# A change to a kernel

A Trainium2 kernel in raw Bass. Each change is traced through the code before it is run; then its result is given, and at the end why.

## The inputs

From the reference program:

~~~python
D_MODEL = 1024
BATCH = 1
SEQ = 256
DEPTH = 1
CTX_LEN = 256
GRID_W = 64
D_FOURIER = D_MODEL // 2
FOURIER_GROUPS = 4
FOURIER_GROUP_DIM = D_FOURIER // FOURIER_GROUPS
D_REC = D_MODEL - D_FOURIER
REC_HEADS = 4
REC_HEAD_DIM = D_REC // REC_HEADS
CHUNK = 64
SUB_CHUNK = 16
N_EXPERTS = 16
EC_CAPACITY_FACTOR = 2
D_EXPERT = 2816
NORM_EPS = 1e-6
D_IN = D_FOURIER + 5 * D_REC
N_ADA = 6
HEAD_DIM = 64
N_ATTN_HEADS = (D_MODEL // 2) // HEAD_DIM
ATTN_WIDTH = N_ATTN_HEADS * HEAD_DIM
MOBA_BLOCK = 256
MOBA_TOPK = 3
Q_CHUNK = 128
SGU_WIDTH = D_MODEL // 2
N_SGU_GROUPS = 8
SGU_GROUP_DIM = SGU_WIDTH // N_SGU_GROUPS
SGU_CHUNK = 128
D_FF = 4 * D_MODEL
N_MOD = 6
IN_WIDTH = 3 * ATTN_WIDTH + 2 * SGU_WIDTH + 2 * D_MODEL
EPS = 1e-6
_first_inputs = second_inputs
_narrow_inputs = second_inputs
DEPTH_3 = 2
N_ATT_HEADS = 8
ATT_WIDTH = N_ATT_HEADS * HEAD_DIM
N_CONV_GROUPS = 8
CONV_WIDTH = 512
MIX_WIDTH = ATT_WIDTH + CONV_WIDTH
IN_COLS = 4 * ATT_WIDTH + 4 * CONV_WIDTH
def setup_inputs(seed=0):
    out = dict(first_inputs(seed))
    for name, value in second_inputs(seed + 1).items():
        if name != "x":
            out[name + "_2"] = value
    for name, value in third_inputs(seed + 2).items():
        if name != "x":
            out[name + "_3"] = value
    return out
def setup_inputs(seed=0):
    import zlib
    import numpy as np
    out = dict(_drawn_inputs(seed))
    spreads = {}
    factors = {'ctx': 2.885,
     'c_ctx': 3.389,
     'g_mix': 4.074,
     'lb_logits': 3.625,
     'g_rec': 7.449,
     'g_ffn': 3.747,
     'b_ada_3': 8.0,
     'pre_norm_g_3': 7.95,
     'rel_bias_3': 8.0,
     'post_norm_g_3': 8.0}
    for name, (base, spread) in spreads.items():
        noise = np.random.default_rng([zlib.crc32(name.encode()), seed]).standard_normal(out[name].shape)
        drawn = base * np.exp(spread * noise) if base else spread * noise
        out[name] = jnp.asarray(drawn.astype(out[name].dtype))
    for name, factor in factors.items():
        out[name] = (out[name] * factor).astype(out[name].dtype)
    return out
~~~

## The kernel

This version passes the check below. Parts that the changes do not touch are left out, as marked.

~~~python
from contextlib import ExitStack
import numpy as np
import concourse.bass as bass
from concourse import mybir
F32 = mybir.dt.float32
F32R = mybir.dt.float32r
I32 = mybir.dt.int32
ALU = mybir.AluOpType
ACT = mybir.ActivationFunctionType
AX_X = mybir.AxisListType.X
P = 128
T = 256
NT = T // P
D = 1024
KD = D // P
EPS = 1e-6
HEADS = 4
EXPERTS = 16
SLOTS = 2 * T // EXPERTS
F_EXP = 2816
CG = 4
FJ = F_EXP // CG
FC = F_EXP // P
ATT = 8
# ... lines 25 to 27 left out
WCOL = 384
UNIT = KD * WCOL
RING = 4
HI = 4
ADA_PASS = 3072
ADA_J = ADA_PASS // CG
EXP_UNITS = 24
LEVELS = 8
# ... lines 36 to 46 left out
CCOL = {}
# ... lines 48 to 52 left out
def constants():
    out = np.zeros((P, NCONST), np.float32)
    def put(name, a):
        at, k = CCOL[name]
# ... lines 57 to 82 left out
    count = sum(((n <= w // 2) & (n % d == 0)).astype(int) for w, d in ((128, 1), (512, 4), (2048, 16)))
    offsets = np.zeros((33, 512), np.float32)
# ... lines 85 to 91 stand in the diff
TAIL = 1
UCOL = T + 2
class Plan:
# ... lines 95 to 109 stand in the diff
        self.blocks += 1
# ... lines 111 to 137 stand in the diff
                it["bank"] = it["b"] % 4
                it["free"] = it["b"] - 3
            if len(units) == 1:
                for it, bank in zip(items[1:], spare):
                    it["bank"] = bank
                    it["free"] = 0
            for it in [it for it in items if "s" in it]:
                for j in range(2 if inside else 1):
                    self.splits[it["s"] + j]["done"] = it["done"]
            units.append(dict(u=u, c0=n * P, w=k * P, items=items))
            after(len(units) - 1)
            n += k
        return units
# ... lines 151 to 153 left out
def out_by(units, n):
    return 1 + max(it["b"] for g in units for it in g["items"]
                   if "flip" not in it and it["n"] <= n < it["n"] + (2 if it["turned"] else 1))
def flipped_by(units, name):
# ... lines 158 to 177 stand in the diff
        w = min(WCOL, D - c0)
        u = plan.unit(2)
        ns = range(c0 // P, (c0 + w) // P)
        proj2.append(dict(u=u, c0=c0, w=w, items=[
            plan.block(u, n == ns[-1] and s == 1, n=n, col=n * P - c0, src=s) for s in (0, 1) for n in ns]))
    out2 = plan.dense(D, lambda n: ["merged"])
    ff1 = plan.dense(FF, lambda n: ["lat"], spare=(6, 7))
    ff2 = []
    for c0 in range(0, D, WCOL):
# ... lines 187 to 189 left out
        at = []
# ... lines 191 to 198 left out
        ff2.append(dict(us=us, c0=c0, w=w, at=at, items=[it for it, _ in at[-1]]))
    in3, out3 = [], []
    for _ in range(LAYERS3):
# ... lines 202 to 205 left out
    ctx = ExitStack()
    with ctx:
        sems = {}
        def S(name):
# ... lines 210 to 221 stand in the diff
        const = sb("const", [P, NCONST])
        conds = sb("conds", [P, KD, 32])
        rows = sb("rows", [P, 2, ADA_J // 2])
        mod = sb("mod", [P, 6, 24])
        modc = sb("modc", [P, 24])
        scl = sb("scl", [P, 8, 8])
        rs = sb("rs", [P, HEADS * T])
        small = sb("small", [P, 64])
# ... lines 230 to 237 stand in the diff
                    return part[:]
# ... lines 239 to 244 left out
        ps = ctx.enter_context(nc.psum_tensor("ps", [P, 8, 512], F32))
        def ar(at, *shape):
            n = 1
            for s in shape:
                n *= s
            a = arena[:, at:at + n]
            if len(shape) == 2:
                a = a.rearrange("p (a b) -> p a b", a=shape[0])
            if len(shape) == 3:
                a = a.rearrange("p (a b c) -> p a b c", a=shape[0], b=shape[1])
            return a
        def C(name):
            at, k = CCOL[name]
            return const[:, at:at + k]
        ident, ones = C("ident"), C("ones")
        def V(name, n=0, k=1):
            return vec[:, VCOL[name] + n:VCOL[name] + n + k]
        K1 = 1024
# ... lines 263 to 294 left out
        SIL = ar(16 * K1, 2, FJ // 2)
        HID = ar(17 * K1, FJ)
        HIDT = ar(18 * K1, FC, SLOTS)
        YE = ar(19 * K1, 256)
# ... lines 299 to 315 stand in the diff
        UA = ar(9 * K1, 4, T)
# ... lines 317 to 324 left out
        WS = ar(20 * K1, ATT, P)
# ... lines 326 to 350 left out
        SUM2 = rs[:, 768:768 + T]
# ... lines 352 to 362 stand in the diff
                return a.rearrange("p (a b c) -> p a b c", a=shape[0], b=shape[1])
            return a
# ... lines 365 to 370 left out
        block = ctx.enter_context(nc.Block())
# ... lines 372 to 380 stand in the diff
                for kc in which:
                    u = ada[p][kc]
                    load(u, slot(u, ADA_PASS), w[kc * P:(kc + 1) * P, h * ADA_PASS:(h + 1) * ADA_PASS])
# ... lines 384 to 388 left out
            sp.dma_start(X[:], inp["xT"]).then_inc(S("x_in"), 16)
            sp.dma_start(vec[:], inp["vec"]).then_inc(S("vec_in"), 16)
            sp.dma_start(const[:, 0:2 * P], inp["const"][:, 0:2 * P]).then_inc(S("small_in"), 16)
            sp.dma_start(CTX, inp["ctxT"]).then_inc(S("x_in"), 16)
# ... lines 393 to 427 stand in the diff
            for g in proj2:
                dst = slot(g["u"], 2, 4, g["w"])
# ... lines 430 to 440 left out
            for c in range(0, KD, 2):
                sp.wait_ge(S("x_final"), c + 2)
                sp.dma_start(out[:, c:c + 2, :], X[:, c:c + 2, :]).then_inc(S("stored"), 16)
            sp.wait_ge(S("stored"), 16 * KD // 2)
# ... lines 445 to 465 stand in the diff
                    pe.wait_ge(S("mod_ready"), p)
                pick = ident.rearrange("p (j c) -> p j c", j=CG)[:, :, 0:4]
                for q in range(6):
                    m = pe.matmul(ps[:, 4, 16 * q:16 * q + 16], rows[:, q // 3, P * (q % 3):P * (q % 3) + P], pick,
                                  start=True, stop=True, skip_group_check=True)
                count(m, "turned")
            def parts(hi, lo, x_hi, x_lo):
                return (hi, x_hi), (lo, x_hi), (hi, x_lo)
            def k_outer(g, lo, src, first, ready, each):
# ... lines 475 to 478 left out
                for k in range(KD):
                    pe.wait_ge(S(ready), first + k + 1)
# ... lines 481 to 489 left out
            def flip(it, ready):
                pe.wait_ge(S("evacuated"), max(it["free"], ready))
# ... lines 492 to 494 left out
            def dense_blocks(units, src, first, after=lambda i: None, ready="x_split", each=lambda k, i: None):
                for gi, g in enumerate(units):
# ... lines 497 to 505 left out
                    for it in g["items"]:
# ... lines 507 to 510 left out
                        pe.wait_ge(S("w_split"), it["s"] + (2 if it["turned"] else 1))
# ... lines 512 to 533 left out
            def dense(units):
                for _ in dense_blocks(units, lambda it: (X_HI, X_LO), split_input()):
                    pass
# ... lines 537 to 578 left out
            lat = split_input()
            split_input()
            def in1_src(it):
                if it["src"] == "lat":
# ... lines 583 to 604 stand in the diff
                        p, kc = todo.pop(0)
                        ada_unit(p, kc)
                        if kc == KD - 1:
                            turn(p)
            pe.wait_ge(S("const_in"), 16)
            for t in range(NT):
                for g in range(HEADS):
# ... lines 612 to 618 stand in the diff
# ... lines 619 to 636 left out
            for n in range(LEVELS):
# ... lines 638 to 667 left out
                if n >= 6:
# ... lines 669 to 672 left out
                    for g in range(4):
                        for t in range(NT):
# ... lines 675 to 681 stand in the diff
# ... lines 682 to 693 left out
            for t in range(NT):
# ... lines 695 to 701 stand in the diff
# ... lines 702 to 720 left out
            pe.wait_ge(S("sel"), 1)
            pe.wait_ge(S("h_tok"), 4)
            for c in range(KD):
                if c >= 4:
                    pe.wait_ge(S("xs_out"), c - 3)
                for t in range(NT):
# ... lines 727 to 734 stand in the diff
# ... lines 735 to 737 left out
                for i in range(2):
                    for t in range(NT):
# ... lines 740 to 746 stand in the diff
            with pe.Fori(0, EXPERTS) as e:
# ... lines 748 to 772 stand in the diff
# ... lines 773 to 778 left out
            rest = raised_dense(in2, True)
# ... lines 780 to 840 left out
            for g in proj2:
                unit_ready(g["u"])
                w = slot(g["u"], 2, 4, g["w"])
                for it in g["items"]:
                    pe.wait_ge(S("evacuated"), it["b"] - 3)
                    pe.wait_ge(S("sgu_read" if it["src"] == 0 else "sgo"), 1)
# ... lines 847 to 873 left out
        def _(act):
            made = {}
            def link(ins, name):
                made[name] = made.get(name, 0) + 1
                ins.then_inc(S(name), 1)
                act.wait_ge(S(name), made[name])
            def mark(ins, name):
# ... lines 881 to 887 stand in the diff
            split_next = [0]
            def high_parts(end, group_end="end"):
# ... lines 890 to 896 stand in the diff
                                        ACT.Copy), "w_high")
                    split_next[0] += 1
            group = ["out1"]
            def evacuate(it, dst, func=ACT.Copy, scale=1.0):
                if "s" in it:
                    high_parts(it["s"] + HI, group[0])
                act.wait_ge(S(it["done"][0]), it["done"][1])
                src = ps[:, it["b"] % 4, 0:T]
# ... lines 905 to 955 left out
            act.activation(conds[:, :, 0:4].rearrange("p k c -> p c k"),
                           vec[:, 0:32].rearrange("p (c k) -> p c k", c=4), ACT.Silu).then_inc(S("conds_ready"), 1)
# ... lines 958 to 960 left out
# ... lines 961 to 972 stand in the diff
            done = 0
            for g in in1:
                for it in g["items"]:
                    n, lat = it["n"], it["src"] == "lat"
# ... lines 977 to 982 left out
                    elif n < 20:
# ... lines 984 to 1012 stand in the diff
# ... lines 1013 to 1023 left out
# ... lines 1024 to 1030 stand in the diff
            for g in range(EXPERTS // 2):
# ... lines 1032 to 1052 stand in the diff
                raise_x(S_IN2, c, "x_new", c + 1)
            roots(True, in2)
            def flip_out(it):
                act.wait_ge(S(it["done"][0]), it["done"][1])
# ... lines 1057 to 1174 left out
        def _(dve):
            made = {}
            def link(ins, name="dve_step"):
                made[name] = made.get(name, 0) + 1
                ins.then_inc(S(name), 1)
                dve.wait_ge(S(name), made[name])
            def waits(name, n):
                dve.wait_ge(S(name), n)
# ... lines 1183 to 1223 left out
            def split(x, c, k=1):
                link(dve.tensor_copy(X_HI[:, c:c + k, :], x[:, c:c + k, :]))
                low(x, X_HI, X_LO, c, k)
# ... lines 1227 to 1244 left out
            def mod_in(p):
                waits("turned", p + 1)
                bias = [V("b_ada", 0, 24), V("b_ada", 24, 24), V("b_ada_2", 0, 24), V("b_ada_2", 24, 24),
                        V("b_ada_3", 0, 24), V("b_ada_3", 24, 24)][p]
                v = ps[:, 4, 0:96].rearrange("p (q j c) -> p j q c", q=6, j=CG)
                bias = bias.rearrange("p (j q) -> p j q", j=CG)
                if p == 0:
                    link(tt(modc[:, :].rearrange("p (j q) -> p j q", j=CG), v[:, :, :, 1], bias, ALU.add))
                link(tt(mod[:, p, :].rearrange("p (j q) -> p j q", j=CG), v[:, :, :, (0, 0, 2, 2, 3, 3)[p]], bias,
                        ALU.add), "mod_ready")
            x_squares = [0]
            def mark(ins, name):
                made[name] = made.get(name, 0) + 1
                ins.then_inc(S(name), 1)
# ... lines 1259 to 1282 left out
            def raised_shift(shift):
                link(dve.tensor_copy(shx[:, :, 0:1], shift.unsqueeze(2)))
                link(ts(shx[:, :, 1:2], shift.unsqueeze(2), 0.125, None, ALU.mult))
                link(dve.tensor_copy(U_HI[:, :, T:UCOL], shx))
                link(tt(U_LO[:, :, T:UCOL], shx, U_HI[:, :, T:UCOL].bitcast(F32), ALU.subtract))
# ... lines 1288 to 1309 left out
            def scale_rows(it):
                waits(*it["done"])
# ... lines 1312 to 1337 left out
            link(tt(small[:, 8:16], lg[:, 8:16], small[:, 32:40], ALU.subtract), "lb_sub")
# ... lines 1339 to 1346 stand in the diff
            link(tt(small[:, 0:8], small[:, 16:24], small[:, 40:48], ALU.mult))
# ... lines 1348 to 1356 left out
            low_parts(starts["in1"] + 3)
# ... lines 1358 to 1366 stand in the diff
                link(ts(FG[:, g, :], FG[:, g, :], small[:, 8 + g:9 + g], small[:, g:g + 1], ALU.mult, ALU.add))
            link(ts(KG, FG, -1.0, 1.0, ALU.mult, ALU.add))
# ... lines 1369 to 1375 stand in the diff
                base = 2 * (n % 2)
# ... lines 1377 to 1390 left out
            for n in range(LEVELS):
# ... lines 1392 to 1405 left out
                if n < LEVELS - 1:
# ... lines 1407 to 1414 stand in the diff
            group[0] = "in2"
# ... lines 1416 to 1453 left out
                link(dve.match_replace(work, small[0:16, 0:8], work, -1.0))
# ... lines 1455 to 1461 stand in the diff
                link(tt(SEL[:, t, :, :], POST[:, t, :].unsqueeze(2).broadcast_to([P, EXPERTS, SLOTS]),
# ... lines 1463 to 1475 stand in the diff
                waits("scattered", e + 2)
                tt(moe, moe, ps[:, 4:8, :], ALU.add).then_inc(S("acc_done"), 1)
                waits("acc_done", e + 2)
            group[0] = "out2"
            for c in range(KD):
# ... lines 1481 to 1498 stand in the diff
                if i < KD:
# ... lines 1500 to 1505 left out
            for c in range(1, KD):
                if c > 1:
                    waits("sum1", c - 1)
# ... lines 1509 to 1514 stand in the diff
# ... lines 1515 to 1676 left out
        def _(pool):
            made = {}
            def link(ins, name="pool_step"):
                made[name] = made.get(name, 0) + 1
                ins.then_inc(S(name), 1)
                pool.wait_ge(S(name), made[name])
# ... lines 1683 to 1703 left out
            pool.wait_ge(S("sel"), 1)
            gate_selection(pool, 1)
            pool.wait_ge(S("xs_out"), KD)
# ... lines 1707 to 1713 stand in the diff
# ... lines 1714 to 1740 left out
    scratch = nc.dram_tensor("bias_rows", (ATT, 129 * 512), F32).ap()
# ... lines 1742 to 1745 left out
~~~

## The check

Each version is built for the chip and then run in the instruction-level simulator with its race detector on. The run must end, and the outputs must be finite and agree with the reference within bounds. A version can fail by a data race, a semaphore race, a deadlock, NaN or inf, wrong values, a read of memory that it has not written, or a refusal by the build. The simulator fills memory that was never written with NaN and refuses most reads of bytes that still belong to an earlier tile.

## Change 1, to the kernel above

~~~diff
--- before.py
+++ after.py
@@ -85,7 +85,13 @@
     offsets[bucket, np.arange(off.size)] = 1.0
     offsets[32, :off.size] = np.where(count > 0, np.log(np.maximum(count, 1)), NEG)
     return out, offsets
-BROW_EVERY = 3
+SLOTS_ALL = 8
+CYCLE = (2, 3, 1, 0)
+EXP_CYCLE = (6, 7, 4) + CYCLE + (5,)
+IN1_ADA = [0, 2, 2, 1, 2, 2, 3, 3, 5]
+DVE_ADA = [(1, k) for k in range(KD)] + [(2, k) for k in range(KD)] + [(3, k) for k in range(4)]
+BROW_AT, SUM1_AT, TURN1_AT, SUM2_AT = 4, 16, 18, 27
+ADA_COND = (0, 0, 2, 2, 3, 3)
 QKV = 10
 FLIP_AT = 13
 FIRST_HEAD = 6
@@ -95,15 +101,27 @@
     def __init__(self):
         self.n = 0
         self.ready = {}
-        self.fill = [0] * RING
+        self.fill = [0] * SLOTS_ALL
+        self.last = [None] * SLOTS_ALL
+        self.before = {}
+        self.where = {}
+        self.used = {}
+        self.counts = {"unit_used": 0, "ada_used": 0}
+        self.turn = 0
         self.blocks = 0
         self.inner = 0
         self.splits = []
-    def unit(self, dmas=1):
+    def unit(self, dmas=1, by="unit_used", at=None):
         u = self.n
         self.n += 1
-        self.fill[u % RING] += 16 * dmas
-        self.ready[u] = self.fill[u % RING]
+        if at is None:
+            at = CYCLE[self.turn % RING]
+            self.turn += 1
+        self.where[u], self.before[u], self.last[at] = at, self.last[at], u
+        self.fill[at] += 16 * dmas
+        self.ready[u] = self.fill[at]
+        self.counts[by] += 1
+        self.used[u] = by, self.counts[by]
         return u
     def block(self, u, last, **kw):
         b = self.blocks
@@ -111,27 +129,27 @@
         return dict(u=u, b=b, last=last, done=self.step(u, last), **kw)
     def step(self, u, last):
         if last:
-            return "unit_used", u + 1
+            return self.used[u]
         self.inner += 1
         return "block_done", self.inner
     def split(self, u, col, w, done=None):
         self.splits.append(dict(u=u, col=col, w=w, done=done))
         return len(self.splits) - 1
-    def dense(self, cols, kinds, turned=(), after=lambda i: None, flips=(), spare=()):
+    def dense(self, cols, kinds, turned=(), after=lambda i: None, flips=(), spare=(), at=lambda i: None):
         units = []
         n = 0
         while n < cols // P:
             inside = any(a <= n < b for a, b in turned)
             end = min([cols // P] + [a for a, _ in turned if a > n])
             k = 2 if inside else min(WCOL // P, end - n)
-            u = self.unit()
+            u = self.unit(at=at(len(units)))
             todo = [(n, which) for which in kinds(n)] if inside else \
                 [e for i in range(n, n + k)
                  for e in [(i, which) for which in kinds(i)] + [(name, t) for m, name in flips if m == i for t in range(NT)]]
-            at = [self.split(u, i * P, k * P) for i in range(k)]
-            assert not inside or at[0] % 2 == 0
+            parts = [self.split(u, i * P, k * P) for i in range(k)]
+            assert not inside or parts[0] % 2 == 0
             items = [self.block(u, i == len(todo) - 1, flip=m, t=which) if isinstance(m, str) else
-                     self.block(u, i == len(todo) - 1, n=m, turned=inside, src=which, col=(m - n) * P, s=at[m - n])
+                     self.block(u, i == len(todo) - 1, n=m, turned=inside, src=which, col=(m - n) * P, s=parts[m - n])
                      for i, (m, which) in enumerate(todo)]
             assert "flip" not in items[-1]
             for it in items:
@@ -158,20 +176,26 @@
     return 1 + max(it["b"] for g in units for it in g["items"] if it.get("flip") == name)
 def build(nc, inp, scratch, out):
     plan = Plan()
-    ada = [[plan.unit() for _ in range(KD)]]
-    ada.append([])
+    ada = [{k: plan.unit() for k in range(KD)}, {}, {}, {}, {}, {}]
+    todo = list(DVE_ADA)
     def ada_after(i):
-        if i < KD:
-            ada[1].append(plan.unit())
-    in1 = plan.dense(3072, lambda n: ["lat", "ctx"] if 8 <= n < 20 else ["lat"], [(8, 12)], ada_after)
-    assert len(ada[1]) == KD
-    ada += [[plan.unit() for _ in range(KD)] for _ in range(2)]
+        for _ in range(IN1_ADA[i]):
+            p, k = todo.pop(0)
+            ada[p][k] = plan.unit(by="ada_used", at=2 + (len(DVE_ADA) - len(todo) - 1) % 2)
+    in1 = plan.dense(3072, lambda n: ["lat", "ctx"] if 8 <= n < 20 else ["lat"], [(8, 12)], ada_after,
+                     at=lambda i: i % 2)
+    assert not todo
+    for p in (3, 4):
+        for k in range(KD):
+            if k not in ada[p]:
+                ada[p][k] = plan.unit()
     out1 = plan.dense(D, lambda n: ["cat"])
-    ada += [[plan.unit() for _ in range(KD)] for _ in range(2)]
-    exp0 = plan.n
-    for _ in range(EXPERTS * EXP_UNITS):
-        plan.unit()
-    assert EXP_UNITS % RING == 0
+    for k in range(KD):
+        ada[5][k] = plan.unit()
+    exp0, pe0 = plan.n, plan.counts["unit_used"]
+    for i in range(EXPERTS * EXP_UNITS):
+        plan.unit(at=EXP_CYCLE[i % SLOTS_ALL])
+    assert EXP_UNITS % SLOTS_ALL == 0
     in2 = plan.dense(4608, lambda n: ["lat"], flips=[(FLIP_AT, "v"), (21, "vs")], spare=(6, 7))
     proj2 = []
     for c0 in range(0, D, WCOL):
@@ -210,12 +234,14 @@
             if name not in sems:
                 sems[name] = ctx.enter_context(nc.semaphore(name))
             return sems[name]
-        w_ready = [S(f"w_ready{i}") for i in range(RING)]
+        w_ready = [S(f"w_ready{i}") for i in range(SLOTS_ALL)]
         def sb(name, shape, dt=F32):
             return ctx.enter_context(nc.sbuf_tensor(name, shape, dt))[:]
         with nc.sbuf_tensor("ring", [P, RING, UNIT], F32) as ring_t:
             ring = ring_t[:]
         ring_lo = sb("ring_lo", [P, RING, UNIT], F32R)
+        with nc.sbuf_tensor("w_hi_raw", [P, HI * KD * P], F32) as w_raw_t:
+            w_raw = w_raw_t[:]
         w_hi = sb("w_hi", [P, HI, KD, P], F32R)
         X = sb("X", [P, KD, T])
         vec = sb("vec", [P, NVEC])
@@ -230,8 +256,9 @@
         WR = sb("WR", [P, KD, EXPERTS])
         cols = sb("cols", [P, 8, KD])
         shx = sb("shx", [P, KD, 2])
-        TMP = sb("TMP", [P, 3, UCOL])
-        VF = sb("VF", [P, 4, T])
+        tail = sb("tail", [P, 776 + 1024])
+        TMP = tail[:, 0:3 * UCOL].rearrange("p (a b) -> p a b", a=3)
+        VF = tail[:, 776:776 + 1024].rearrange("p (a b) -> p a b", a=4)
         def arena_parts(name, at, n):
             with nc.sbuf_tensor(name + "_before", [P, at], F32):
                 with nc.sbuf_tensor(name, [P, n], F32R) as part:
@@ -299,17 +326,18 @@
         XCUR = ar(19 * K1 + 256, KD, SLOTS)
         PGCUR = ar(19 * K1 + 512, T)
         MOE = ar(2 * K1, KD, T)
-        AFFT = ar(21 * K1, T)
-        WORK = ar(21 * K1 + 256, T)
-        MASK = ar(21 * K1 + 512, T)
-        POS = ar(21 * K1 + 768, T)
-        AFF = ar(22 * K1, NT, EXPERTS)
-        POST = ar(22 * K1 + 32, NT, EXPERTS)
-        ONE = ar(22 * K1 + 256, T)
-        RELB = ar(23 * K1, ATT, P)
+        WORK = ar(256, T)
+        MASK = ar(512, T)
+        POS = ar(768, T)
+        AFF = rs[:, 512:544].rearrange("p (t e) -> p t e", t=NT)
+        POST = rs[:, 544:576].rearrange("p (t e) -> p t e", t=NT)
+        ONE = rs[:, 576:832]
         OFFS = ar(24 * K1, 512)
         REL = ar(22 * K1, ATT)
-        BROW = ar(25 * K1, 2, 512)
+        BROW = ar(25 * K1, 512)
+        ACC = (ar(0, 2 * ADA_J), tail[:, 0:2 * ADA_J])
+        SLOT = [ring[:, i, :] for i in range(RING)] + \
+            [w_raw[:, 0:UNIT], ar(4 * K1, UNIT), ar(20 * K1, UNIT), ar(23 * K1, UNIT)]
         QA2 = ar(2 * K1, 4, T)
         KA2 = ar(3 * K1, 4, T)
         VA = ar(23 * K1 + 8, NT, 512)
@@ -352,11 +380,11 @@
         S_IN2, S_FF1, S_IN3, GF2_IN2, GF2_IN3, MIX_COL = 0, 1, 2, 4, 5, 6
         def col(i, c):
             return cols[:, i, c:c + 1]
-        def slot(u, *shape, of=ring):
+        def slot(u, *shape, of=None):
             n = 1
             for s in shape:
                 n *= s
-            a = of[:, u % RING, 0:n]
+            a = SLOT[plan.where[u]][:, 0:n] if of is None else of[:, plan.where[u], 0:n]
             if len(shape) == 2:
                 return a.rearrange("p (a b) -> p a b", a=shape[0])
             if len(shape) == 3:
@@ -372,9 +400,10 @@
         @block.sync
         def _(sp):
             def load(u, dst, src):
-                if u >= RING:
-                    sp.wait_ge(S("unit_used"), u - RING + 1)
-                sp.dma_start(dst, src).then_inc(w_ready[u % RING], 16)
+                if plan.before[u] is not None:
+                    name, n = plan.used[plan.before[u]]
+                    sp.wait_ge(S(name), n)
+                sp.dma_start(dst, src).then_inc(w_ready[plan.where[u]], 16)
             def load_ada(p, which=range(KD)):
                 w, h = [(inp["w_ada"][0], 0), (inp["w_ada"][0], 1), (inp["w_ada_2"][0], 0),
                         (inp["w_ada_2"][0], 1), (inp["w_ada_3"][0], 0), (inp["w_ada_3"][1], 0)][p]
@@ -393,35 +422,42 @@
             sp.dma_start(REL[0:33, :], inp["rel"]).then_inc(S("rel_in"), 16)
             sp.dma_start(OFFS[0:33, :], inp["offsets"]).then_inc(S("rel_in"), 16)
             load_ada(0)
+            dve_ada = iter(DVE_ADA)
             def after_in1(i):
-                if i < KD:
-                    load_ada(1, [i])
+                for _ in range(IN1_ADA[i]):
+                    p, k = next(dve_ada)
+                    load_ada(p, [k])
                 if i == 2:
                     sp.dma_start(const[:, 2 * P:], inp["const"][:, 2 * P:]).then_inc(S("const_in"), 16)
                     sp.dma_start(WF, inp["w_fourier"][0].rearrange("g c d -> c g d")).then_inc(S("late_in"), 16)
                     sp.dma_start(WR[:], inp["w_router"][0].rearrange("(k p) e -> p k e", p=P)).then_inc(S("late_in"), 16)
             load_dense(in1, inp["w_in"][0], after_in1)
-            for p in (2, 3):
-                load_ada(p)
+            load_ada(3, range(4, KD))
+            load_ada(4)
             load_dense(out1, inp["w_out"][0])
-            for p in (4, 5):
-                load_ada(p)
+            load_ada(5, range(1))
             gate = inp["w_exp_gate"].rearrange("a e (k p) f -> (a e) p k f", p=P)
             up = inp["w_exp_up"].rearrange("a e (k p) f -> (a e) p k f", p=P)
             down = inp["w_exp_down"].rearrange("a e (p c) d -> (a e) p (c d)", p=P)
-            with sp.Fori(0, EXPERTS) as e:
-                for k in range(EXP_UNITS):
-                    sp.wait_ge(S("unit_used"), e * EXP_UNITS + (exp0 + k - RING + 1))
-                    s = (exp0 + k) % RING
-                    if k < 16:
-                        src = (gate if k < 8 else up)[e, :, k % 8, :]
-                        dst = ring[:, s, 0:F_EXP]
-                    else:
-                        c0 = 3 * (k - 16)
-                        c1 = min(c0 + 3, FC)
-                        src = down[e, :, c0 * D:c1 * D]
-                        dst = ring[:, s, 0:(c1 - c0) * D]
-                    sp.dma_start(dst, src).then_inc(w_ready[s], 16)
+            def load_expert(i):
+                e, k = divmod(i, EXP_UNITS)
+                if k < 16:
+                    load(exp0 + i, slot(exp0 + i, F_EXP), (gate if k < 8 else up)[e, :, k % 8, :])
+                else:
+                    c0 = 3 * (k - 16)
+                    c1 = min(c0 + 3, FC)
+                    load(exp0 + i, slot(exp0 + i, (c1 - c0) * D), down[e, :, c0 * D:c1 * D])
+            sp.wait_ge(S(plan.used[out1[0]["u"]][0]), plan.used[out1[0]["u"]][1])
+            sp.wait_ge(S("bias_stored"), 16 * ATT)
+            load_expert(0)
+            load_expert(1)
+            load_ada(5, range(1, KD))
+            sp.wait_ge(S(plan.used[out1[-1]["u"]][0]), plan.used[out1[-1]["u"]][1])
+            for i in range(2, 7):
+                load_expert(i)
+            sp.wait_ge(S("xs"), KD)
+            for i in range(7, EXPERTS * EXP_UNITS):
+                load_expert(i)
             load_dense(in2, inp["w_in_2"][0])
             pa = inp["w_proj_attn_2"][0].rearrange("(k p) n -> p k n", p=P)
             pb = inp["w_proj_sgu_2"][0].rearrange("(k p) n -> p k n", p=P)
@@ -445,21 +481,32 @@
         @block.tensor
         def _(pe):
             def unit_ready(u):
-                pe.wait_ge(w_ready[u % RING], plan.ready[u])
+                pe.wait_ge(w_ready[plan.where[u]], plan.ready[u])
             def count(ins, name):
                 ins.then_inc(S(name), 1)
             def ada_unit(p, kc):
                 u = ada[p][kc]
                 unit_ready(u)
-                if kc == 0 and p > 0:
+                first = (p, kc) in ((0, 0), (4, 0), (5, 0))
+                if first and p > 0:
                     pe.wait_ge(S("rows_out"), p)
                 for i in range(2):
                     for j in range(CG):
                         at = ADA_J * j + ADA_J // 2 * i
                         m = pe.matmul(ps[32 * j:32 * j + 32, 6 + i, 0:ADA_J // 2], conds[:, kc, :],
-                                      ring[:, u % RING, at:at + ADA_J // 2], start=(kc == 0),
+                                      slot(u, ADA_PASS)[:, at:at + ADA_J // 2], start=first,
                                       stop=(kc == KD - 1), skip_group_check=True)
                 count(m, "unit_used")
+            def ada_sum(p):
+                pe.wait_ge(S("rows_out"), p)
+                pe.wait_ge(S("ada_used"), min(KD * p, len(DVE_ADA)))
+                for i in range(2):
+                    for j in range(CG):
+                        at = ADA_J * (j % 2) + ADA_J // 2 * i
+                        m = pe.matmul(ps[32 * j:32 * j + 32, 6 + i, 0:ADA_J // 2], ones[:, 0:32],
+                                      ACC[j // 2][:, at:at + ADA_J // 2], start=True, stop=(p < 3),
+                                      skip_group_check=True)
+                count(m, "ada_summed")
             def turn(p):
                 pe.wait_ge(S("rows_out"), p + 1)
                 if p > 0:
@@ -583,22 +630,22 @@
                     return X_HI, X_LO
                 pe.wait_ge(S("x_split"), 2 * KD)
                 return C_HI, C_LO
-            rest = dense_blocks(in1, in1_src, lat, lambda i: ada_unit(1, i) if i < KD else None)
             pe.wait_ge(S("mod_ready"), 1)
-            for h in range(ATT):
-                for _ in range(BROW_EVERY):
-                    next(rest)
-                pe.wait_ge(S("relb"), 1)
-                if h >= 2:
-                    pe.wait_ge(S("brow_out"), h - 1)
-                m = pe.matmul(ps[:, 4 + h % 2, 0:511], RELB[0:33, h, :], OFFS[0:33, 0:511], start=True, stop=True)
-                count(m, "brow")
-            for _ in rest:
-                pass
-            pe.wait_ge(S("brow_out"), ATT)
-            turn(1)
+            for i, _ in enumerate(dense_blocks(in1, in1_src, lat)):
+                if i == BROW_AT:
+                    pe.wait_ge(S("rel_in"), 32)
+                    m = pe.matmul(ps[0:ATT, 5, 0:511], REL[0:33, :], OFFS[0:33, 0:511], start=True, stop=True)
+                    count(m, "brow")
+                if i == SUM1_AT:
+                    ada_sum(1)
+                if i == TURN1_AT:
+                    turn(1)
+                if i == SUM2_AT:
+                    ada_sum(2)
+            turn(2)
+            ada_sum(3)
             pe.wait_ge(S("evacuated"), in1[-1]["items"][-1]["b"] + 1)
-            todo = [(2, k) for k in range(KD)] + [(3, k) for k in range(KD)]
+            todo = [(3, k) for k in range(4, KD)] + [(4, k) for k in range(KD)]
             def fill(k):
                 for _ in range(k):
                     if todo:
@@ -612,7 +659,7 @@
                     m = pe.matmul(ps[:, 2 * t + g // 2, T * (g % 2):T * (g % 2) + T], U[:, g, P * t:P * t + P],
                                   C("dft_feat"), start=True, stop=True)
             count(m, "dft_feat")
-            fill(2)
+            fill(1)
             pe.wait_ge(S("dft_out"), 1)
             for g in range(HEADS):
                 for i, w in enumerate(("dft_cos", "dft_sin")):
@@ -675,7 +722,7 @@
                             m = pe.matmul(ps[:, 5, P * g:P * g + P], KT[:, t, 4 * i + g, :], VC[:, t, P * g:P * g + P],
                                           start=(t == 0), stop=(t == 1))
                     count(m, "s0")
-                fill(2 if n < LEVELS - 1 else 0)
+                fill((1 + n % 2) if n < LEVELS - 1 else 0)
             pe.wait_ge(S("level_out"), LEVELS + 1)
             pe.wait_ge(S("s0_out"), 2)
             for h in range(HEADS):
@@ -695,7 +742,8 @@
                 m = pe.matmul(ps[:, 6 + t, :], ones, ROOTS[:, HEADS * t:HEADS * t + HEADS, :], start=True, stop=True)
             count(m, "o_spread")
             dense(out1)
-            todo += [(4, k) for k in range(KD)] + [(5, k) for k in range(KD)]
+            assert not todo
+            todo += [(5, k) for k in range(KD)]
             sum_squares()
             fill(3)
             pe.wait_ge(S("modulated"), 3 * KD)
@@ -727,8 +775,6 @@
                     m = pe.matmul(ps[:, c % 4, :], HTOK[:, t, P * c:P * c + P], SEL[:, t, :, :],
                                   start=(t == 0), stop=(t == NT - 1))
                 count(m, "xs")
-                if c % 2:
-                    fill(1)
             for t in range(NT):
                 pe.wait_ge(S(f"gated{t}"), 1)
             for g in range(EXPERTS // 2):
@@ -740,7 +786,7 @@
                         m = pe.transpose(ps[:, g % 4, T * i + P * t:T * i + P * t + P],
                                          PG[:, t, 2 * g + i, :], ident)
                 count(m, "pgt")
-            fill(16)
+            assert not todo
             pe.wait_ge(S("mod_ready"), 6)
             pe.wait_ge(S("pgt_out"), EXPERTS // 2)
             pe.sem_inc(S("scattered"), 1)
@@ -748,25 +794,25 @@
                 pe.wait_ge(S("xcur"), e + 1)
                 pe.wait_ge(S("hid_done"), e + 1)
                 for k in range(16):
-                    s = (exp0 + k) % RING
-                    pe.wait_ge(w_ready[s], e * (16 * EXP_UNITS // RING) + plan.ready[exp0 + k])
+                    s = plan.where[exp0 + k]
+                    pe.wait_ge(w_ready[s], e * (16 * EXP_UNITS // SLOTS_ALL) + plan.ready[exp0 + k])
                     for i in range(2):
                         for j in range(CG):
                             at = FJ * j + FJ // 2 * i
                             m = pe.matmul(ps[32 * j:32 * j + 32, 2 * (k // 8) + i, 0:FJ // 2], XCUR[:, k % 8, :],
-                                          ring[:, s, at:at + FJ // 2], start=(k % 8 == 0), stop=(k % 8 == 7),
+                                          SLOT[s][:, at:at + FJ // 2], start=(k % 8 == 0), stop=(k % 8 == 7),
                                           skip_group_check=True)
                     count(m, "unit_used")
                 pe.wait_ge(S("hid_t"), e + 1)
                 pe.wait_ge(S("acc_done"), e + 1)
                 for k in range(16, EXP_UNITS):
-                    s = (exp0 + k) % RING
-                    pe.wait_ge(w_ready[s], e * (16 * EXP_UNITS // RING) + plan.ready[exp0 + k])
+                    s = plan.where[exp0 + k]
+                    pe.wait_ge(w_ready[s], e * (16 * EXP_UNITS // SLOTS_ALL) + plan.ready[exp0 + k])
                     c0 = 3 * (k - 16)
                     for c in range(c0, min(c0 + 3, FC)):
                         for j in range(CG):
                             at = D * (c - c0) + T * j
-                            m = pe.matmul(ps[32 * j:32 * j + 32, 4, 0:T], HIDT[:, c, :], ring[:, s, at:at + T],
+                            m = pe.matmul(ps[32 * j:32 * j + 32, 4, 0:T], HIDT[:, c, :], SLOT[s][:, at:at + T],
                                           start=(c == 0), stop=(c == FC - 1), skip_group_check=True)
                     count(m, "unit_used")
                 pe.wait_ge(S("ye"), e + 1)
@@ -881,7 +927,8 @@
                 made[name] = made.get(name, 0) + 1
                 ins.then_inc(S(name), 1)
             def rows_out(p):
-                act.wait_ge(S("unit_used"), ada[p][-1] + 1)
+                name, n = ("ada_summed", p) if p in (1, 2) else plan.used[ada[p][KD - 1]]
+                act.wait_ge(S(name), n)
                 if p > 0:
                     act.wait_ge(S("turned"), p)
                 mark(act.activation(rows[:, :, :], ps[:, 6:8, 0:ADA_J // 2], ACT.Copy), "rows_out")
@@ -890,7 +937,7 @@
                 while split_next[0] < min(end, starts[group_end]):
                     s = split_next[0]
                     c = plan.splits[s]
-                    act.wait_ge(w_ready[c["u"] % RING], plan.ready[c["u"]])
+                    act.wait_ge(w_ready[plan.where[c["u"]]], plan.ready[c["u"]])
                     if s >= HI:
                         act.wait_ge(S(plan.splits[s - HI]["done"][0]), plan.splits[s - HI]["done"][1])
                     mark(act.activation(w_hi[:, s % HI, :, :], slot(c["u"], KD, c["w"])[:, :, c["col"]:c["col"] + P],
@@ -961,12 +1008,8 @@
             root()
             rows_out(0)
             def bias_row(h):
-                act.wait_ge(S("brow"), h + 1)
-                if h >= 2:
-                    act.wait_ge(S(f"bias_stored{h % 2}"), 16 * (h // 2))
-                link(act.activation(BROW[:, h % 2, 0:511], ps[:, 4 + h % 2, 0:511], ACT.Copy), "brow_out")
-                act.dma_start(scratch[h:h + 1, 0:P * 512].rearrange("a (q j) -> q (a j)", q=P)[:, 0:511],
-                              BROW[:, h % 2, 0:511]).then_inc(S(f"bias_stored{h % 2}"), 16)
+                act.dma_start(scratch[h:h + 1, 0:P * 512].rearrange("a (q j) -> a q j", q=P)[:, :, 0:511],
+                              BROW[h:h + 1, 0:511].unsqueeze(1).broadcast_to([1, P, 511])).then_inc(S("bias_stored"), 16)
             high_parts(starts["in1"] + 3)
             modulate(H, mod[:, 0, 0:8], rooted=True, high=X_HI)
             modulate(HC, modc[:, 0:8], src=CTX, rooted=True, high=C_HI)
@@ -984,29 +1027,34 @@
                         evacuate(it, (FG if lat else FGC)[:, n - 12, :], ACT.Sigmoid)
                     else:
                         evacuate(it, SG[:, n - 20, :], ACT.Silu)
+                    if done == BROW_AT:
+                        act.wait_ge(S("brow"), 1)
+                        link(act.activation(BROW[0:ATT, 0:511], ps[0:ATT, 5, 0:511], ACT.Copy), "brow_out")
+                    if BROW_AT < done <= BROW_AT + ATT:
+                        bias_row(done - BROW_AT - 1)
+                    if done == SUM1_AT:
+                        rows_out(1)
+                    if done == SUM2_AT:
+                        rows_out(2)
                     done += 1
-                    if done % BROW_EVERY == 0 and done <= ATT * BROW_EVERY:
-                        bias_row(done // BROW_EVERY - 1)
-            rows_out(1)
             act.wait_ge(S("dft_feat"), 1)
             mark(act.activation(ar(2 * K1, 4, 512), ps[:, 0:4, :], ACT.Copy), "dft_out")
             act.wait_ge(S("dft_tok"), 1)
             mark(act.activation(Z, ps[:, 0:4, 0:T], ACT.Copy), "z_out")
             act.wait_ge(S("fourier"), 1)
             mark(act.activation(CAT[:, 0:HEADS, :], ps[:, 0:4, 0:T], ACT.Copy), "fourier_out")
+            rows_out(3)
             for i in range(4):
                 act.wait_ge(S("kt"), i + 1)
                 k = 4 * (i % 2)
                 mark(act.activation(KT[:, i // 2, k:k + 4, :], ps[:, 5, :].rearrange("p (g d) -> p g d", g=4),
                                     ACT.Copy), "kt_out")
-                if i == 0:
-                    rows_out(2)
             for i in range(2):
                 act.wait_ge(S("s0"), i + 1)
                 mark(act.activation(S0[:, 4 * i:4 * i + 4, :], ps[:, 5, :].rearrange("p (g d) -> p g d", g=4),
                                     ACT.Copy), "s0_out")
                 if i == 0:
-                    rows_out(3)
+                    rows_out(4)
             group[0] = "in2"
             high_parts(starts["out1"] + 3)
             act.preload_act_table(ACT.Sqrt)
@@ -1024,7 +1072,7 @@
             for t in range(NT):
                 mark(act.activation(AFF[:, t, :], AFF[:, t, :], ACT.Exp, bias=small[:, 40 + t:41 + t],
                                     accum_out=small[:, 42 + t:43 + t]), "aff_exp")
-            rows_out(4)
+            rows_out(5)
             for c in range(KD):
                 act.wait_ge(S("xs"), c + 1)
                 mark(act.activation(XS[:, c, :], ps[:, c % 4, :], ACT.Copy), "xs_out")
@@ -1032,21 +1080,18 @@
                 act.wait_ge(S("pgt"), g + 1)
                 mark(act.activation(PGT[:, 2 * g:2 * g + 2, :], ps[:, g % 4, :].rearrange("p (e t) -> p e t", e=2),
                                     ACT.Copy), "pgt_out")
-            rows_out(5)
-            for i in range(2):
-                act.wait_ge(S(f"bias_stored{i}"), 16 * ATT // 2)
-            act.wait_ge(S("sel"), 1)
+            with act.Fori(0, EXPERTS) as e:
+                act.wait_ge(S("unit_used"), e * EXP_UNITS + (pe0 + 8))
+                act.wait_ge(S("hid_done"), e + 1)
+                act.activation(SIL, ps[:, 0:2, 0:FJ // 2], ACT.Silu).then_inc(S("sil"), 1)
+                act.wait_ge(S("unit_used"), e * EXP_UNITS + (pe0 + EXP_UNITS))
+                act.wait_ge(S("scattered"), e + 1)
+                act.activation(YE, ps[:, 4, 0:T], ACT.Copy).then_inc(S("ye"), 1)
+            group[0] = "out2"
+            act.wait_ge(S("unit_used"), pe0 + EXPERTS * EXP_UNITS)
             act.dma_start(WS, inp["w_sgu"]).then_inc(S("sgu_in"), 16)
             act.dma_start(GS, inp["g_sgu"]).then_inc(S("sgu_in"), 16)
             act.dma_start(BS, inp["b_sgu"]).then_inc(S("sgu_in"), 16)
-            with act.Fori(0, EXPERTS) as e:
-                act.wait_ge(S("unit_used"), e * EXP_UNITS + (exp0 + 8))
-                act.wait_ge(S("hid_done"), e + 1)
-                act.activation(SIL, ps[:, 0:2, 0:FJ // 2], ACT.Silu).then_inc(S("sil"), 1)
-                act.wait_ge(S("unit_used"), e * EXP_UNITS + (exp0 + EXP_UNITS))
-                act.wait_ge(S("scattered"), e + 1)
-                act.activation(YE, ps[:, 4, 0:T], ACT.Copy).then_inc(S("ye"), 1)
-            group[0] = "out2"
             high_parts(starts["in2"] + 3)
             act.preload_act_table(ACT.Sqrt)
             for c in range(KD):
@@ -1339,8 +1384,6 @@
             waits("x_in", 32)
             for c in range(KD):
                 square(c, X)
-            waits("rel_in", 32)
-            link(dve.tensor_copy(RELB[0:33, :, :], REL[0:33, :].unsqueeze(2).broadcast_to([33, ATT, P])), "relb")
             waits("lb_exp", 1)
             link(tt(small[:, 32:40], small[:, 16:24], small[:, 24:32], ALU.add))
             link(dve.reciprocal(small[:, 40:48], small[:, 32:40]))
@@ -1358,9 +1401,36 @@
             for parts in ((H, X_HI, X_LO), (HC, C_HI, C_LO)):
                 for c in range(KD):
                     low_modulated(c, *parts)
-            for g in in1:
-                for it in g["items"]:
+            to_add = iter(DVE_ADA)
+            def add_ada(k):
+                for _ in range(k):
+                    p, kc = next(to_add)
+                    u = ada[p][kc]
+                    waits(f"w_ready{plan.where[u]}", plan.ready[u])
+                    c = conds[:, kc, ADA_COND[p]:ADA_COND[p] + 1]
+                    if kc == 0:
+                        if p > 1:
+                            waits("ada_summed", p - 1)
+                    else:
+                        waits("ada_used", made["ada_used"])
+                    for i in range(2):
+                        w = slot(u, ADA_PASS)[:, 2 * ADA_J * i:2 * ADA_J * (i + 1)]
+                        if kc == 0:
+                            ins = ts(ACC[i], w, c, None, ALU.mult)
+                        else:
+                            ins = stt(ACC[i], w, c, ACC[i], ALU.mult, ALU.add)
+                    mark(ins, "ada_used")
+            done = 0
+            for gi, g in enumerate(in1):
+                share = IN1_ADA[gi + 1] if gi + 2 < len(in1) else (3, 2)[gi + 2 - len(in1)]
+                for i, it in enumerate(g["items"]):
                     low_parts(it["s"] + HI)
+                    n = len(g["items"])
+                    add_ada(share * (i + 1) // n - share * i // n)
+                    if done == TURN1_AT + 1:
+                        mod_in(1)
+                    done += 1
+            waits("ada_summed", 3)
             waits("evacuated", in1[-1]["items"][-1]["b"] + 1)
             link(dve.memset(AT, 0.0))
             for g in range(8):
@@ -1369,7 +1439,7 @@
             for d in range(2):
                 link(tt(QG[:, 4 * d:4 * d + 4, :], Q, FG[:, 4 * d:4 * d + 4, :], ALU.mult),
                      "qk_first" if d == 0 else "kg_ready")
-            mod_in(1)
+            mod_in(2)
             waits("const_in", 16)
             def level_out(n, level):
                 waits("level", n + 1)
@@ -1407,8 +1477,8 @@
                     o = nxt[n % 2][:, 0:4 * nb]
                     link(tt(o, pair[:, :, 0], pair[:, :, 1], ALU.mult))
                     cur = o
-                if n in (5, 7):
-                    mod_in(n // 2)
+                if n in (3, 7):
+                    mod_in(3 + n // 7)
             level_out(LEVELS, LEVELS)
             waits("fourier_out", 1)
             split(CAT, 0, HEADS)
@@ -1455,7 +1525,7 @@
             link(ts(mask, work, 0.0, None, ALU.is_lt))
             link(dve.tensor_tensor_scan(pos, one, mask, 0.0, ALU.mult, ALU.add))
             link(tt(pos, pos, mask, ALU.mult), "pos")
-            mod_in(4)
+            mod_in(5)
             waits("pos_turned", 1)
             link(dve.tensor_copy(POST, ps[:, 5, 0:32].rearrange("p (t e) -> p t e", t=NT)))
             for t in range(NT):
@@ -1463,13 +1533,12 @@
                         C("slots").unsqueeze(1).broadcast_to([P, EXPERTS, SLOTS]), ALU.is_equal),
                      "dve_step" if t == 0 else "sel")
             gate_selection(dve, 0)
-            mod_in(5)
             link(dve.memset(MOE, 0.0), "acc_done")
             dve.sem_inc(S("hid_done"), 1)
             moe = MOE.rearrange("p (j i) t -> p j (i t)", j=CG)
             with dve.Fori(0, EXPERTS - 1) as e:
                 waits("sil", e + 1)
-                waits("unit_used", e * EXP_UNITS + (exp0 + 16))
+                waits("unit_used", e * EXP_UNITS + (pe0 + 16))
                 tt(HID.rearrange("p (i f) -> p i f", i=2), SIL, ps[:, 2:4, 0:FJ // 2], ALU.mult).then_inc(S("hid_done"), 1)
                 waits("hid_done", e + 2)
                 dve.transpose(HIDT, HID.rearrange("p (q c) -> p c q", c=FC)).then_inc(S("hid_t"), 1)
@@ -1481,18 +1550,17 @@
                 link(stt(X[:, c, :], MOE[:, c, :], mod[:, 1, 16 + c:17 + c], X[:, c, :], ALU.mult, ALU.add))
             link(dve.memset(rs[:, T:UCOL], 1.0))
             raised_scale(S_IN2, V("g_mix_2", 0, 8), mod[:, 2, 8:16], V("g_final", 0, 8), GF2_IN2)
-            raised_shift(mod[:, 2, 0:8])
             raised_scale(S_FF1, V("g_ffn_2", 0, 8), mod[:, 3, 8:16])
             raised_scale(S_IN3, V("pre_norm_g_3", 0, 8), mod[:, 4, 8:16], V("g_final_2", 0, 8), GF2_IN3)
             raised_scale(S_IN3 + 1, V("pre_norm_g_3", 8, 8), mod[:, 5, 8:16])
             for l in range(LAYERS3):
                 link(tt(cols[:, MIX_COL + l, :], V("post_norm_g_3", 8 * l, 8), mod[:, 4 + l, 16:24], ALU.mult))
-            waits("sgu_in", 48)
-            link(tt(WS, WS, C("tri").unsqueeze(1).broadcast_to([P, ATT, P]), ALU.mult))
             waits("sil", EXPERTS)
-            waits("unit_used", exp0 + EXPERTS * EXP_UNITS - EXP_UNITS + 16)
+            waits("unit_used", pe0 + EXPERTS * EXP_UNITS - EXP_UNITS + 16)
             link(tt(HID.rearrange("p (i f) -> p i f", i=2), SIL, ps[:, 2:4, 0:FJ // 2], ALU.mult), "hid_last")
             dve.transpose(HIDT, HID.rearrange("p (q c) -> p c q", c=FC)).then_inc(S("hid_t"), 1)
+            waits("unit_used", pe0 + EXPERTS * EXP_UNITS)
+            raised_shift(mod[:, 2, 0:8])
             low_parts(starts["in2"] + 3)
             waits("scattered", EXPERTS + 1)
             for i in range(KD + 2):
@@ -1509,6 +1577,9 @@
                 mark(tt(SQ[:, 0, :], SQ[:, 0, :], SQ[:, c, :], ALU.add), "sum1")
             row_roots(True, in2)
             def gating_values(h):
+                if h == 1:
+                    waits("sgu_in", 48)
+                    link(tt(WS, WS, C("tri").unsqueeze(1).broadcast_to([P, ATT, P]), ALU.mult))
                 if h == 4:
                     waits("vs_sq", 2)
                     link(ts(small[:, 44:46], small[:, 44:46], 1.0 / 512, EPS, ALU.mult, ALU.add), "vs_mean")
@@ -1707,7 +1778,7 @@
             pool.wait_ge(S("pgt_out"), EXPERTS // 2)
             xs = XS.rearrange("p k (e s) -> p k e s", e=EXPERTS)
             with pool.Fori(0, EXPERTS) as e:
-                pool.wait_ge(S("unit_used"), e * EXP_UNITS + (exp0 - 8))
+                pool.wait_ge(S("unit_used"), e * EXP_UNITS + (pe0 - 8))
                 pool.tensor_copy(XCUR, xs[:, :, e, :]).then_inc(S("xcur"), 1)
                 pool.wait_ge(S("scattered"), e + 1)
                 pool.tensor_copy(PGCUR, PGT[:, e, :]).then_inc(S("pgcur"), 1)
~~~

### Trace

1. Hunks in order.
- Constants: eight weight slots, `CYCLE`, `EXP_CYCLE`, `IN1_ADA`, `DVE_ADA`, and the positions `SUM1_AT = 16`, `TURN1_AT = 18`, `SUM2_AT = 27`.
- `Plan`: per-slot history, counters `unit_used` and `ada_used`, parameter `at`.
- `build`: 20 ada units go to slots 2 and 3 during in1; experts use eight slots.
- Buffers: `w_raw` under `w_hi`; `tail` holds `TMP` and `VF`; `AFF`, `POST`, `ONE` move to `rs`; `WORK`, `MASK`, `POS` move to the low arena; `BROW` shrinks; `ACC` and `SLOT` are new.
- SP: loads wait for the slot's previous unit; expert loads are unrolled.
- PE: `ada_sum` into banks 6 and 7, one bias product in bank 5, fewer fills.
- ACT: `rows_out` and bias DMAs placed inside in1; the `WS` load moves after the experts.
- DVE: `add_ada` inside in1, shifted `mod_in` calls, later `raised_shift`.
- Pool: `pe0` in place of `exp0`.

2. Units of in1. 24 column blocks; block range 8 to 12 is turned. Widths are 3, 3, 2, then 2, 2 (turned), then 3, 3, 3, 3: nine units, matching the nine entries of `IN1_ADA`, whose sum is 20 = 8 + 8 + 4. Splits: unit 0 has 0-2, unit 1 3-5, unit 2 6-7, unit 3 8-9, unit 4 10-11, unit 5 12-14, unit 6 15-17, unit 7 18-20, unit 8 21-23. Items: 3, 3, 2, 2, 2, 6, 6, 5, 3, so 32; unit 4 holds items 10 and 11, unit 5 items 12-17, unit 6 18-23, unit 7 24-28. In unit 5 each n gives lat and ctx, so items 12, 13 use split 12, items 14, 15 split 13, items 16, 17 split 14.

3. Slots. ada 0 takes turns 0-7 (slots 2,3,1,0 twice). In1 alternates 0 and 1. The remaining 12 ada units take turns 8-19, out1 turns 20-22 (slots 2, 3, 1), ada 5 turns 23-30. Dense units therefore stay in slots 0-3, so `of=ring_lo` is in bounds. 24 divided by 8 is 3, so each slot gains 48 per expert, which equals `16 * EXP_UNITS // SLOTS_ALL`. Closed.

4. Load order against plan order. Expert units 0 and 1 (slots 6, 7) are loaded before `ada[5][1..7]`, though planned later. Those slots differ from the ada slots 0-3, so no slot's own order changes. Slot 6 covers 20K-23K and slot 7 23K-26K; `REL`, `OFFS` and `BROW` lie there. `sp.wait_ge(S("bias_stored"), 16 * ATT)` needs all eight DMAs of `BROW`, after brow read `REL` and `OFFS`. Closed for those names.

5. `w_raw` is the memory of `w_hi`. Slot 4 is first written by expert unit 2, after the last out1 unit is used. The in2 high parts come after ACT waits `pe0 + EXPERTS * EXP_UNITS`, and `starts["in2"]` caps the earlier `high_parts`. Closed.

6. PE sums. `ada_sum(3)` starts the group with `stop=(p < 3)` false, and units (3,4)..(3,7) continue it with `start=first` false. The DVE waits for `ada_used` before each add with `kc > 0`, and for `ada_summed` before the first one of passes 2 and 3, so `ACC` is ordered in its chain. Each `ACC` part is 1536 columns, and `tail` has 1800. Closed.

7. DVE shares. `share` for gi = 0..8 is 2, 2, 1, 2, 2, 3, 3, 3, 2: total 20. Running totals: 2, 4, 5, 7, 9, 12, 15, 18, 20. Within unit 4 (gi = 4, n = 2, share 2) the division gives one add after item 10 and one after item 11. These are list entries 7 and 8. Entry 7 is (1, 7); entry 8 is (2, 0).

8. Entry 8 reaches `if kc == 0: if p > 1: waits("ada_summed", p - 1)`, so the DVE stops after `low_parts` for item 11 until `ada_summed` is 1. The wait protects `ACC` from being overwritten before PE reads it. Question: can PE get to `ada_sum(1)` while the DVE stands there?

9. What has the DVE lowered by then? Both items of unit 4 carry `s=parts[m - n]` with m = n, so s = 10. The call is `low_parts(it["s"] + HI)`, which is `low_parts(14)`. Its body is left out; its ACT twin stops with `while split_next[0] < min(end, starts[group_end])`, so the end is exclusive, and both are primed with `starts["in1"] + 3`. Splits 0-13 are lowered; split 14 waits for the next call, for item 12, which asks for 16. That call follows the stopped add on the same queue.

10. What does PE need? `ada_sum(1)` runs at `i == SUM1_AT`, the seventeenth yield of `dense_blocks`. One yield per item is consistent with ACT's `done == SUM1_AT` after it has evacuated item 16. The place of the yield inside the item is left out; the `for i, _ in enumerate(...)` form and ACT's order fit a yield after the block's matmuls. Item 16 uses split 14 and is not turned, so before it stands `pe.wait_ge(S("w_split"), it["s"] + (2 if it["turned"] else 1))`: `w_split` must reach 15. It stands at 14.

11. The cycle: DVE waits for `ada_summed` 1 before lowering split 14; PE waits for `w_split` 15 before item 16; `ada_sum(1)` follows item 16. ACT can raise split 14's high part (it needs only split 10's completion), but the printed low-part path is on the DVE. `ada_used` 8 itself is satisfied by entry 7, so that is not the blocker. Had the sum come after item 14 or 15 (split 13), the same wait would clear.

12. The second sum as a comparison. Entry 16, (3, 0), is the second add of unit 7: share 3 over five items gives adds at item indices 25, 27, 28, so it falls at item 27, split 19. By then `low_parts(23)` has covered splits to 22. PE reaches item 27 needing split 19, and `ada_used` 16 is met by entry 15. It closes. `mod_in(1)` comes at item 19 (split 15, lowered to 18), and `turn(1)` at item 18 needs split 15. It closes too, so only the first sum fails.

13. SP cannot break the cycle. Unit 5 goes to slot 1 after unit 3 is used; entries 7 and 8 load behind it, needing entries 5 and 6. They arrive, and the missing event is still the lowering of split 14.

14. Remaining places. `WORK`, `MASK`, `POS` and `ONE` now share memory with names whose definitions are left out, so their overlaps cannot be settled. The moved `WS` load has `waits("sgu_in", 48)` before the product with `tri`. `raised_shift` is now after all expert units are used.

15. Weighing. The cycle of steps 8 to 11 does not depend on timing: it follows from queue order and counts, early in in1, ahead of any possible aliasing fault. Its one unseen support is where `dense_blocks` yields and that `low_parts` ends exclusively; both fit the printed twin and counts. The forecast is a hang, with DVE at `ada_summed` and PE at `w_split`.

Verdict before the run: it deadlocks (chance of passing: 14 in 100).

### Result

The version deadlocked.

~~~text
DeadlockException: Deadlock detected!
simulate(): machine quiescent with 22 timeline(s) still parked — deadlock:
  core 0 I-10538: parked on SemWait { wait: SyncWait { sync_type: semaphore, id: 131, ant_name: Some("ada_summed"), wait_mode: sem_ge_imm, wait_value: Some(1), wait_reg: None }, receive_overhead_ns: 7 }
  core 0 I-108: parked on SemWait { wait: SyncWait { sync_type: semaphore, id: 113, ant_name: Some("ada_used"), wait_mode: sem_ge_imm, wait_value: Some(9), wait_reg: None }, receive_overhead_ns: 0 }
  core 0 I-13003: parked on SemWait { wait: SyncWait { sync_type: semaphore, id: 129, ant_name: Some("evacuated"), wait_mode: sem_ge_imm, wait_value: Some(32), wait_reg: None }, receive_overhead_ns: 35 }
[cut]
~~~

## Trying a fix

Step 11 of the trace names this cycle. The parked `ada_summed` 1 is the DVE's wait before entry 8; `ada_used` 9 is SP's wait to reload entry 8's slot. `SUM1_AT = 16` needs split 14, so the sum belongs at an item at or below 15.

~~~diff
--- before.py
+++ after.py
@@ -91,5 +91,5 @@
 IN1_ADA = [0, 2, 2, 1, 2, 2, 3, 3, 5]
 DVE_ADA = [(1, k) for k in range(KD)] + [(2, k) for k in range(KD)] + [(3, k) for k in range(4)]
-BROW_AT, SUM1_AT, TURN1_AT, SUM2_AT = 4, 16, 18, 27
+BROW_AT, SUM1_AT, TURN1_AT, SUM2_AT = 4, 14, 18, 27
 ADA_COND = (0, 0, 2, 2, 3, 3)
 QKV = 10
~~~

Item 14 uses split 13, already lowered by `low_parts(14)`, and entry 7 supplies `ada_used` 8, so PE reaches the sum while the DVE waits. ACT's `rows_out(1)` moves with the constant and still precedes `turn(1)`. The second sum at item 27 closes by the same count. The remaining risk is a fault that the hang hid, chiefly an overlap of `ACC`, `WORK`, `MASK` or the new slots with buffers in left-out lines. Chance of passing: 68 in 100.

The patched version passed the check.

The patched version passed in the simulator and was not run on a chip. The run confirms that the hang is gone and that no later fault shows there. The patch cures the cycle: it takes the sum and `rows_out(1)` two items earlier, adds no wait and keeps the whole change. Shifting a share in `IN1_ADA`, so that entry 8 follows a later `low_parts`, is another place to mend; it is untested. Item 15 is only the upper limit for the sum: SP loads entry 7 behind unit 5, which waits until item 9 has freed slot 1, so a sum before item 9 would hang as well.

## Why change 1 failed

The rule comes from the code: an engine runs its queue in order, so work placed behind a wait cannot supply what that wait's signaller needs. Before the change PE ran pass 1 itself through `ada_unit(1, i)`, and no DVE wait for a PE sum stood between two `low_parts` calls of the in1 loop. A chip would hang too; the Trainium skill's page on hangs lists an unsatisfiable set of waits as a cause.

The trace in hindsight. The forecast was right, and for the right cause; steps 8 to 11 decided it, and a recount of shares, items, slots and splits agrees with them.

Steps 9 and 10 rested on left-out bodies: an exclusive end in `low_parts` and one yield per item after its matmuls. Both runs are consistent with these: with an end one higher, or a yield before the item's wait, `w_split` would not hold PE short of a sum at item 16. The printed part of the message does not show PE's own wait, so its stop at `w_split` 15 is inferred from the counts and from the pass with 14. Step 13 agrees with the message's SP line. Step 12's count for the second sum is borne out by the pass, with `SUM2_AT` still 27. Step 14's doubt about overlaps in `WORK`, `MASK`, `POS` and `ONE` is settled for the simulator only: the patched version keeps those lines. Two overlaps could be read from the page, which step 14 missed: `ACC[0]` is `ar(0, 2 * ADA_J)` and covers `WORK`, `MASK` and `POS`, and `ONE` shares columns 768 to 831 of `rs` with `SUM2`. Step 15 was wrong to put the cycle early in in1 and ahead of any possible aliasing fault: the DVE stops after item 11 of 32, and entries 0 to 7 have written `ACC` by then. The trace named no second fault, and none showed.

To carry over. When accumulation work is interleaved with a pipeline that prepares operands on the same in-order queue, count how far preparation has run when that queue blocks, and check that the engine it waits for needs no operand beyond that count before it signals.
